# Last-chunk tail: row-major order for the final output matmuls, and split normalisation and stores for the last two row tiles

A Trainium2 kernel in raw Bass, reviewed for correctness before it was run.

## The reference

~~~python
import math
import jax, jax.numpy as jnp
from jax import lax
import numpy as np
D_MODEL = 1024
BATCH = 1
SEQ = 2048
DEPTH = 1
W_A = D_MODEL // 2
CONV_A_WIDTH = 31
DIFF_HEAD_DIM = 64
N_DIFF_HEADS = 4
W_B = N_DIFF_HEADS * 2 * DIFF_HEAD_DIM
W_C = D_MODEL // 2
CONV_C_WIDTH = 3
N_BRANCH = 3
Q_BLOCK = 128
NORM_EPS = 1e-6
SUBLN_EPS = 1e-5
SPLIT_SIZES = (W_A, W_A, W_A,
               W_B, W_B, W_B, W_B,
               W_C, W_C, W_C, W_C,
               N_BRANCH * D_MODEL)
N_IN = sum(SPLIT_SIZES)
SPLIT_IDX = tuple(int(i) for i in np.cumsum(SPLIT_SIZES)[:-1])
kernel_name = "hybrid_conformer_diffattn_shortconv_gated"
def rmsnorm(x, g, eps=NORM_EPS):
    xf = x.astype(jnp.float32)
    y = xf * lax.rsqrt(jnp.mean(xf * xf, axis=-1, keepdims=True) + eps)
    return (y * g.astype(jnp.float32)).astype(x.dtype)
def layernorm(x, g, b, eps=NORM_EPS):
    xf = x.astype(jnp.float32)
    mu = jnp.mean(xf, axis=-1, keepdims=True)
    var = jnp.mean(jnp.square(xf - mu), axis=-1, keepdims=True)
    y = (xf - mu) * lax.rsqrt(var + eps)
    return (y * g.astype(jnp.float32) + b.astype(jnp.float32)).astype(x.dtype)
def causal_depthwise_conv(u, w):
    k, c = w.shape
    return lax.conv_general_dilated(
        u, w[:, None, :].astype(u.dtype), window_strides=(1,), padding=[(k - 1, 0)],
        dimension_numbers=("NWC", "WIO", "NWC"), feature_group_count=c)
def diff_attention(q, k, v, lam):
    b, s, h, _, dh = q.shape
    nb = s // Q_BLOCK
    qf = q.astype(jnp.float32) * (dh ** -0.5)
    kf = k.astype(jnp.float32)
    vf = v.astype(jnp.float32)
    q_blocks = jnp.moveaxis(qf.reshape(b, nb, Q_BLOCK, h, 2, dh), 1, 0)
    starts = jnp.arange(nb, dtype=jnp.int32) * Q_BLOCK
    kpos = jnp.arange(s, dtype=jnp.int32)
    def one_block(args):
        qb, start = args
        scores = jnp.einsum("bqhmd,bkhmd->bhmqk", qb, kf)
        qpos = start + jnp.arange(Q_BLOCK, dtype=jnp.int32)
        causal = kpos[None, :] <= qpos[:, None]
        scores = jnp.where(causal, scores, -jnp.inf)
        p = jax.nn.softmax(scores, axis=-1)
        a = p[:, :, 0] - lam * p[:, :, 1]
        return jnp.einsum("bhqk,bkhe->bqhe", a, vf)
    o = lax.map(one_block, (q_blocks, starts))
    return jnp.moveaxis(o, 0, 1).reshape(b, s, h, 2 * dh)
def setup_inputs(seed: int = 0) -> dict:
    key = jax.random.key(seed)
    ks = jax.random.split(key, 20)
    f32 = jnp.float32
    nrm = lambda k, shape, scale: jax.random.normal(k, shape, f32) * scale
    return {
        "x": jax.random.normal(ks[0], (BATCH, SEQ, D_MODEL), f32),
        "norm_g": 1.0 + nrm(ks[1], (DEPTH, D_MODEL), 0.05),
        "w_in": nrm(ks[2], (DEPTH, D_MODEL, N_IN), D_MODEL ** -0.5),
        "gate_b": nrm(ks[3], (DEPTH, N_BRANCH * D_MODEL), 0.02),
        "conv_a_w": nrm(ks[4], (DEPTH, CONV_A_WIDTH, W_A), CONV_A_WIDTH ** -0.5),
        "conv_a_b": nrm(ks[5], (DEPTH, W_A), 0.02),
        "ln_a_g": 1.0 + nrm(ks[6], (DEPTH, W_A), 0.05),
        "ln_a_b": nrm(ks[7], (DEPTH, W_A), 0.02),
        "w_a_out": nrm(ks[8], (DEPTH, W_A, D_MODEL), W_A ** -0.5),
        "lam_q1": nrm(ks[9], (DEPTH, DIFF_HEAD_DIM), 0.1),
        "lam_k1": nrm(ks[10], (DEPTH, DIFF_HEAD_DIM), 0.1),
        "lam_q2": nrm(ks[11], (DEPTH, DIFF_HEAD_DIM), 0.1),
        "lam_k2": nrm(ks[12], (DEPTH, DIFF_HEAD_DIM), 0.1),
        "subln_g": 1.0 + nrm(ks[13], (DEPTH, 2 * DIFF_HEAD_DIM), 0.05),
        "w_b_out": nrm(ks[14], (DEPTH, W_B, D_MODEL), W_B ** -0.5),
        "conv_c_w": nrm(ks[15], (DEPTH, CONV_C_WIDTH, W_C), CONV_C_WIDTH ** -0.5),
        "w_c_out": nrm(ks[16], (DEPTH, W_C, D_MODEL), W_C ** -0.5),
        "w_o": nrm(ks[17], (DEPTH, D_MODEL, D_MODEL), D_MODEL ** -0.5),
        "final_g": 1.0 + nrm(ks[18], (D_MODEL,), 0.05),
    }
def reference(x, norm_g, w_in, gate_b, conv_a_w, conv_a_b, ln_a_g, ln_a_b, w_a_out,
              lam_q1, lam_k1, lam_q2, lam_k2, subln_g, w_b_out, conv_c_w, w_c_out,
              w_o, final_g):
    b, s, _ = x.shape
    for l in range(DEPTH):
        h = rmsnorm(x, norm_g[l])
        proj = h @ w_in[l].astype(h.dtype)
        (a_val, a_gate, a_z, q, k, v, b_z,
         c_b, c_c, c_x, c_z, gates) = jnp.split(proj, SPLIT_IDX, axis=-1)
        u = a_val * jax.nn.sigmoid(a_gate)
        u = causal_depthwise_conv(u, conv_a_w[l]) + conv_a_b[l].astype(u.dtype)
        u = jax.nn.silu(layernorm(u, ln_a_g[l], ln_a_b[l]))
        y_a = (u * jax.nn.silu(a_z)) @ w_a_out[l].astype(u.dtype)
        lam_init = 0.8 - 0.6 * math.exp(-0.3 * l)
        lam = (jnp.exp(jnp.sum(lam_q1[l].astype(jnp.float32) * lam_k1[l].astype(jnp.float32)))
               - jnp.exp(jnp.sum(lam_q2[l].astype(jnp.float32) * lam_k2[l].astype(jnp.float32)))
               + lam_init)
        qh = q.reshape(b, s, N_DIFF_HEADS, 2, DIFF_HEAD_DIM)
        kh = k.reshape(b, s, N_DIFF_HEADS, 2, DIFF_HEAD_DIM)
        vh = v.reshape(b, s, N_DIFF_HEADS, 2 * DIFF_HEAD_DIM)
        o = diff_attention(qh, kh, vh, lam)
        o = rmsnorm(o, subln_g[l], SUBLN_EPS) * (1.0 - lam_init)
        o = o.reshape(b, s, W_B).astype(x.dtype)
        y_b = (o * jax.nn.silu(b_z)) @ w_b_out[l].astype(o.dtype)
        yc = c_b * causal_depthwise_conv(c_c * c_x, conv_c_w[l])
        y_c = (yc * jax.nn.silu(c_z)) @ w_c_out[l].astype(yc.dtype)
        g = jax.nn.sigmoid(gates + gate_b[l].astype(gates.dtype)).reshape(b, s, N_BRANCH, D_MODEL)
        merged = g[:, :, 0] * y_a + g[:, :, 1] * y_b + g[:, :, 2] * y_c
        x = x + merged @ w_o[l].astype(merged.dtype)
    return rmsnorm(x, final_g)
_drawn_inputs = setup_inputs
def setup_inputs(seed=0):
    import zlib
    import numpy as np
    out = dict(_drawn_inputs(seed))
    spreads = {}
    factors = {'gate_b': 8.0,
     'conv_a_b': 8.0,
     'ln_a_g': 5.205,
     'ln_a_b': 24.757,
     'lam_q1': 30.025,
     'lam_k1': 44.299,
     'lam_k2': 34.584,
     'subln_g': 4.714,
     'lam_q2': 8.0}
    for name, (base, spread) in spreads.items():
        noise = np.random.default_rng([zlib.crc32(name.encode()), seed]).standard_normal(out[name].shape)
        drawn = base * np.exp(spread * noise) if base else spread * noise
        out[name] = __import__('jax').numpy.asarray(drawn.astype(out[name].dtype))
    for name, factor in factors.items():
        out[name] = (out[name] * factor).astype(out[name].dtype)
    return out
~~~

## The kernel before

This version passed the check below.

Parts that the change does not touch are left out, as marked.

~~~python
from contextlib import ExitStack
import concourse.bass as bass
from concourse import mybir
import numpy as np
F32 = mybir.dt.float32
F32R = mybir.dt.float32r
ALU = mybir.AluOpType
ACT = mybir.ActivationFunctionType
AX = mybir.AxisListType
P = 128
D = 1024
SEQ = 2048
CHUNK = 512
NCHUNK = SEQ // CHUNK
NT = CHUNK // P
KT = D // P
H = 4
KB = 4
TAPS_A = 31
TAPS_C = 3
HALO_A = TAPS_A - 1
HALO_C = TAPS_C - 1
HEAD_TILES = 11
Q_, K_, AG, AV, V_, AZ, CC_, BZ, CX, CB, CZ = range(HEAD_TILES)
M_OUT = 8
NORM_EPS = 1e-6
SUBLN_EPS = 1e-5
LAM_INIT = 0.8 - 0.6 * 1.0
MASKED = -(2.0 ** 100)
FLT_MAX = float(np.finfo(np.float32).max)
OMAX = 2.0 ** 64
OSCALE = 2.0 ** -4
QSCALE = 0.125
COL_CW = 0
COL_CB = COL_CW + H * TAPS_A
COL_LG = COL_CB + H
COL_LB = COL_LG + H
COL_CC = COL_LB + H
COL_GB = COL_CC + H * TAPS_C
COL_SG = COL_GB + 3 * M_OUT
COL_NG = COL_SG + 1
COLS = COL_NG + KT
W_SLOTS = 3
W_GA = H * HEAD_TILES
W_MID = W_GA + M_OUT
W_YA = W_MID + 3 * M_OUT
W_FIN = W_YA + M_OUT // 2
WO_T = 8
W_CHUNK = W_FIN + WO_T
PARTS = 6
FIN_SIGNALS = WO_T + 3
SPAN = PARTS * W_CHUNK
END = SPAN * NCHUNK
HEAD_STEPS = PARTS * HEAD_TILES
G_GA = H * HEAD_TILES
G_MID = G_GA + M_OUT
G_YA = G_MID + 4 * M_OUT
G_CHUNK = G_YA + M_OUT
BANK_CHUNK = G_CHUNK // 2
# ... lines 60 to 108 left out
SCORE_AT = 17
SCORE_SPAN = 55
MAX_LAG = (1, 1, 1, 1)
EXP_LAG = (2, 2, 2, 2)
MAX_ODD = (-15, -5, -3, -1)
EXP_ODD = (-14, -4, -1, -1)
WDIFF_LAG = (3, 3, 3, 3)
WEXP_LAG = (4, 4, 4, 4)
SUM_LAG = (5, 5, 5, 5)
SCALE_LAG = (6, 6, 4, 6)
COMB_LAG = (8, 7, 7, 7)
TURN_LAG = (12, 11, 10, 10)
TURN_GAP = (8, 6, 4, 3)
HI_LAG = (0, 0, 0, -1)
LO_LAG = (1, 1, 1, 0)
PV_LAG = (4, 4, 4, 4)
OCOPY_LAG = (5, 5, 5, 5)
CLAMP_LAG = (6, 6, 6, 6)
OSQ_LAG = (7, 7, 7, 7)
OSUM_LAG = (10, 10, 10, 9)
OVAR_LAG = (11, 11, 11, 10)
OPOW_LAG = (11, 11, 11, 11)
OSCALE_LAG = (13, 13, 13, 12)
STORE_LAG = (0, 14, 14, 13)
BACK_LAG = (0, 24, 24, 24)
ZB_LAG = (0, 32, 32, 32)
ZBHI_LAG = (0, 33, 33, 33)
ZBLO_LAG = (0, 34, 34, 34)
DIRECT_SPREAD = (19, 15, 15, 15)
DIRECT_ZB = (19, 16, 16, 16)
DIRECT_HI = (20, 17, 17, 17)
DIRECT_LO = (21, 18, 18, 18)
Q_LO_AT = 3
K_LO_AT = 1
Z_AT = 1
VTURN_AT = 42
VHI_AT = 43
VLO_AT = 44
ZCHI_AT = 69
ZCLO_AT = 70
LN_AT = (408, 408, 408, 414)
LN_CENTER_AT = 2
LN_SQ_AT = 3
LN_ADD_AT = 5
LN_VAR_AT = 10
LN_POW_AT = 10
LN_SPREAD_AT = 13
LN_APPLY_AT = 15
LN_TANH_AT = 18
LN_PROD_AT = 21
ZA_HI_AT = 23
ZA_LO_AT = 24
X_LOAD_AT = (436, 440)
XN_AT = (452, 444, 444, 0)
XS_AT = (468, 460, 460, 0)
XT_LOADS = 4
XT_LOAD_AT = (459, 451, 451, 0)
XT_LOAD_STEP = 6
XRES_STEP = 4
XT_AT = (469, 461, 461, 0)
XT_STEP = 5
XT_HI = 1
XT_LO = 2
GATE_END = PARTS * (W_GA + 1)
MID_STEPS = 3 * PARTS
MID_AT = PARTS * W_MID
YA_AT = PARTS * W_YA
FIN_AT = PARTS * W_FIN
# ... lines 177 to 185 left out
UNITS = [unit_table(c) for c in range(NCHUNK)]
# ... lines 187 to 201 left out
TURNED = [turned_table(c) for c in range(NCHUNK)]
# ... lines 203 to 206 left out
SPARE = 14
# ... lines 208 to 217 left out
STORES = (2 * H - 1) * (NCHUNK - 1)
# ... lines 219 to 238 left out
HEAD_TAPS = (58, 46, 24, 0)
HEADS_FROM = 40
HEADS_TO = 264
AFTER_FROM = 268
DVE_SPLITS = 44
DVE_SPLIT_AT = 3
OPENING_LAG = 2
OPENING = [(r, k - OPENING_LAG * r) for k in range(KT + OPENING_LAG) for r in range(2)
# ... lines 247 to 260 left out
ROOMS = [room_table(c) for c in range(NCHUNK)]
TAPS = [tap_table(c) for c in range(NCHUNK)]
# ... lines 263 to 276 left out
TURN = turn_table()
LAST_O = [TURN["s", c, H - 1, 1] for c in range(NCHUNK)]
def build(nc, x, x_t, w_stream, cols, final_g, lam_v, out, kd, vd, ws, rs):
    with ExitStack() as ctx:
        def sb(name, shape, dt=F32):
            return ctx.enter_context(nc.sbuf_tensor(name, shape, dt))
        def psum(name, shape):
            return ctx.enter_context(nc.psum_tensor(name, shape, F32))
        def sem(name):
            return ctx.enter_context(nc.semaphore(name))
        hT = sb("hT", [P, 2, KT, CHUNK], F32R)
        KM = sb("KM", [P, 2, SEQ], F32R)
        VM = sb("VM", [P, SEQ // P, 2 * P], F32R)
        mTh = KM[:, :, :].rearrange("p m (k n) -> p (m k) n", n=CHUNK)
        mTl = VM[:, :, :].rearrange("p (m k) n -> p m (k n)", m=M_OUT)
        PX = sb("PX", [P, 2, KB, 2, CHUNK])
        xres = PX[:, 1, :, :, :].rearrange("p t m n -> p t (m n)")
        ZA = sb("ZA", [P, 2, KB, CHUNK], F32R)
        QM = ZA[:, 0, 0:2, :]
        AT = ZA[:, 1, :, :].rearrange("p (u a) n -> p u a n", u=2)
        ZB = sb("ZB", [P, 2, KB, CHUNK], F32R)
        ZC = sb("ZC", [P, 2, KB, CHUNK], F32R)
        Wraw = sb("Wraw", [P, 2, D])
        Wp = sb("Wp", [P, W_SLOTS, 2, D], F32R)
        SZA = sb("SZA", [P, H, CHUNK])
        UC = sb("UC", [P, H, CHUNK])
        UA = sb("UA", [P, H * (HALO_A + CHUNK)])
        U4 = UA[:, :].rearrange("p (h n) -> p h n", h=H)
        AS = UA[:, 0:H * CHUNK].rearrange("p (h n) -> p h n", h=H)
        ffull = UA[:, D:2 * D]
        V2 = sb("V2", [P, HALO_C + CHUNK])
        VT = V2[:, 0:CHUNK]
        ACCS = sb("ACCS", [P, 2, CHUNK])
        ACC, ACC2 = ACCS[:, 0, :], ACCS[:, 1, :]
        junk = ACCS[:, :, :].rearrange("p a n -> p (a n)")
        CT = sb("CT", [P, CHUNK])
        lamt = CT[:, 0:256].rearrange("p (a n) -> p a n", n=64)
        Y = sb("Y", [P, CHUNK])
        TG = sb("TG", [P, 2, CHUNK])
        SZB = sb("SZB", [P, CHUNK])
        LT = [SZB[:, :], Y[:, :], ACC2, VT]
# ... lines 318 to 339 left out
        PJ = [psum(f"PJ{b}", [P, CHUNK]) for b in range(2)]
        SC = [psum(f"SC{b}", [P, 2, CHUNK]) for b in range(2)]
        TB = psum("TB", [P, CHUNK])
        OB = psum("OB", [P, CHUNK])
        FIRST_BANKS = [OB, SC[1][:, 1, :]]
        FIN_BANKS = [[SC[0][:, 0, :], SC[0][:, 1, :], SC[1][:, 0, :], SC[1][:, 1, :]],
# ... lines 346 to 368 left out
        osum_done, ovar_ready, opow_done, on_ready, o_spread, zf_ready = (
            sem("osum_done"), sem("ovar_ready"), sem("opow_done"), sem("on_ready"), sem("o_spread"), sem("zf_ready"))
        o_copied, gate_copied, scale_stored = sem("o_copied"), sem("gate_copied"), sem("scale_stored")
        scale_loaded = sem("scale_loaded")
        zb_hi, zb_lo = sem("zb_hi"), sem("zb_lo")
        zcf_ready, zc_hi, zc_lo = sem("zcf_ready"), sem("zc_hi"), sem("zc_lo")
        conv_done, ln_sum, ln_mean, ln_d, ln_sq, ln_sqsum, var_done = (
            sem("conv_done"), sem("ln_sum"), sem("ln_mean"), sem("ln_d"), sem("ln_sq"), sem("ln_sqsum"), sem("var_done"))
        ln_var, ln_pow, ln_diag, ln_bcast, ln_n, ln_tanh = (
            sem("ln_var"), sem("ln_pow"), sem("ln_diag"), sem("ln_bcast"), sem("ln_n"), sem("ln_tanh"))
        zaf_ready, za_hi, za_lo = sem("zaf_ready"), sem("za_hi"), sem("za_lo")
        s_ready, acc_ready, mt_hi, mt_lo = sem("s_ready"), sem("acc_ready"), sem("mt_hi"), sem("mt_lo")
        xsq_done, xvar_ready, xpow_done, x_diag_ready = (
            sem("xsq_done"), sem("xvar_ready"), sem("xpow_done"), sem("x_diag_ready"))
        x_spread_done, h_full, h_hi, h_lo = sem("x_spread_done"), sem("h_full"), sem("h_hi"), sem("h_lo")
        rsq_done, rvar_ready, rpow_done, row_ready = (
            sem("rsq_done"), sem("rvar_ready"), sem("rpow_done"), sem("row_ready"))
        const_pool = sem("const_pool")
        lam_dot, lam_exp = sem("lam_dot"), sem("lam_exp")
        dve_step = sem("dve_step")
        def room(r):
            return PX[:, r // (2 * KB), r // 2 % KB, r % 2, :]
        def probs(c, h, t, j, m):
            return room(ROOMS[c][0][h, t, j, m][0])
        def room_free(eng, done):
            if done is not None:
                eng.wait_ge(comb_done if done[0] == "comb" else t_done, done[1])
        def pair_rooms(c):
            if c > 0:
                return [Wraw[:, 0, k * 2 * P:(k + 1) * 2 * P] for k in range(4)]
            return [room(SPARE + k // 2)[:, k % 2 * 2 * P:(k % 2 + 1) * 2 * P] for k in range(4)]
        OV = Wraw[:, 1, 0:2 * P]
# ... lines 401 to 403 left out
        def merged(m):
            return PX[:, 1, m % 4, m // 4, :]
        def xrow(t):
            return (SZA if t < 2 else UC)[:, 2 * (t % 2):2 * (t % 2) + 2, :].rearrange("p a n -> p (a n)")
        xdiag = SZB
# ... lines 409 to 415 left out
        def weight_used(eng, c, i):
            if i < W_FIN:
                eng.wait_ge(group_done, G_CHUNK * c + last_group(i) + 1)
            elif i < W_CHUNK - 1:
                eng.wait_ge(fin_done, FIN_SIGNALS * c + i - W_FIN + 1)
            else:
                eng.wait_ge(fin_done, FIN_SIGNALS * (c + 1))
        block = ctx.enter_context(nc.Block())
        @block.sync
        def _(sp):
# ... lines 426 to 428 left out
            def store_split(w):
                k = w % W_SLOTS
                sp.wait_ge(w_lo, w + 1)
                sp.dma_start(ws[w, :, :, :], Wp[:, k, :, :].bitcast(F32)).then_inc(w_stored[k], 16)
            def load_split(c, i):
                k, before = weight_slot(c, i), W_CHUNK * c + i - W_SLOTS
# ... lines 435 to 437 left out
                if c == 1:
                    sp.wait_ge(w_stored[i % W_SLOTS], 16 * (i // W_SLOTS + 1))
                sp.dma_start(Wp[:, k, :, :].bitcast(F32), ws[i, :, :, :]).then_inc(w_back[k], 16)
            def load_x(c, t):
                if t < 2:
                    wait(sp, zaf_ready, H * c)
                else:
                    wait(sp, za_lo, H * c)
                sp.dma_start(xrow(t), x[0, c * CHUNK + t * P:c * CHUNK + (t + 1) * P, :]).then_inc(x_loaded[t], 16)
            def load_xt(c, q):
                n = KT // XT_LOADS
# ... lines 449 to 459 left out
            def load_keys(c, h, j):
                if h == 0:
                    sp.wait_ge(fin_done, FIN_SIGNALS * c)
                    sp.wait_ge(k_stored, 16 * H * c)
                else:
# ... lines 465 to 467 left out
            def load_values(c, h, j):
                if h == 0:
                    sp.wait_ge(fin_done, FIN_SIGNALS * c)
                    sp.wait_ge(v_stored, 16 * H * c)
                else:
# ... lines 473 to 480 left out
            def store_values(c, h):
                sp.wait_ge(tb_free, TURN["v", c, h] + 1)
                sp.dma_start(vd[h, :, NT * c:NT * (c + 1), :],
                             VM[:, NT * c:NT * (c + 1), :].bitcast(F32)).then_inc(v_stored, 16)
            def store_rows(c, t):
                sp.wait_ge(row_ready, NT * c + t + 1)
                sp.dma_start(out[0, c * CHUNK + t * P:c * CHUNK + (t + 1) * P, :], xres[:, t, :]
                             ).then_inc(out_stored, 16)
            for t in range(NT):
                load_x(0, t)
# ... lines 491 to 501 left out
            for c in range(NCHUNK):
                for p in range(SPAN):
# ... lines 504 to 535 left out
                    if p == LN_AT[c] + LN_POW_AT + 1:
                        sp.wait_ge(var_done, c + 1)
                        sp.dma_start(ffull, final_g[0:1, :].to_broadcast([P, D])).then_inc(f_loaded, 16)
                    if c < NCHUNK - 1:
                        if p == X_LOAD_AT[0]:
                            load_x(c + 1, 0)
                            load_x(c + 1, 1)
                        if p == X_LOAD_AT[1]:
                            load_x(c + 1, 2)
                            load_x(c + 1, 3)
                        for q in range(XT_LOADS):
                            if p == XT_LOAD_AT[c] + XT_LOAD_STEP * q:
                                load_xt(c + 1, q)
                    for t in range(NT):
                        if p == FIN_AT + 5 + XRES_STEP * t:
                            load_xres(c, t)
            for t in range(NT):
                store_rows(NCHUNK - 1, t)
            sp.wait_ge(out_stored, 16 * NT * NCHUNK)
            sp.wait_ge(k_stored, 16 * H * (NCHUNK - 1))
            sp.wait_ge(scale_stored, 16 * STORES)
            sp.wait_ge(v_stored, 16 * H * (NCHUNK - 1))
        @block.tensor
        def _(pe):
            def weight_ready(c, i):
                if c == 0:
                    pe.wait_ge(w_lo, i + 1)
                else:
                    k, w = weight_slot(c, i), W_CHUNK * c + i
                    pe.wait_ge(w_back[k], 16 * (w // W_SLOTS - (W_CHUNK - 1 - k) // W_SLOTS))
            def project(c, r, i, ktiles, rhs, lo, hi, off=0):
                slot = weight_slot(c, i)
                for n in range(lo, hi):
                    k, q = divmod(n, 3)
# ... lines 570 to 572 left out
                if hi == 3 * ktiles:
                    mm.then_inc(group_done, 1)
            def free_bank(c, r):
                if r == 1:
                    wait(pe, fin_freed, 8 * c)
                if c > 0 or r > 3:
                    wait(pe, pj_free[bank(r)], bank_use(c, r))
            def opening_part(p):
                for n in range(4 * p, 4 * p + 4):
# ... lines 582 to 587 left out
                    project(0, r, r, KT, hT, 3 * k + q, 3 * k + q + 1)
            def row_part(c, r, i, part):
                if part == 0:
                    weight_ready(c, i)
                    free_bank(c, r)
                project(c, r, i, KT, hT, 4 * part, 4 * part + 4)
            def y_part(c, m, g, i, part, off):
                r = y_group(m, g)
                if part == 0:
                    weight_ready(c, i)
                    free_bank(c, r)
                    if m == 0 and g == 1:
                        pe.wait_ge(zb_lo, 2 * H * (c + 1))
                    if m == 0 and g == 2:
                        pe.wait_ge(zc_lo, H * (c + 1))
                    if m == 0 and g == 0:
                        pe.wait_ge(za_lo, H * (c + 1))
                project(c, r, i, KB, (ZA, ZB, ZC)[g], 4 * part, 4 * part + 4, off)
            def fin_part(c, i, part):
                half, w = i // 4, W_FIN + i
                if part == 0:
                    weight_ready(c, w)
                    if half == 0:
                        pe.wait_ge(mt_lo, M_OUT * c + 2 * (i + 1))
                    if i == 0:
                        for k in range(2):
                            pe.wait_ge(sc_free[k], units_before(c + 1) // 2)
                    if i == 4:
                        pe.wait_ge(ln_var, c + 1)
                        pe.wait_ge(pj_free[0], BANK_CHUNK * (c + 1))
                for n in range(4 * part, 4 * part + 4):
                    t, kk, q = n // 6, n // 3 % 2, n % 3
                    k = 2 * (i % 4) + kk
                    if i == 4 and n in (12, 18):
                        pe.wait_ge(fin_freed, 8 * c + t - 1)
                    mm = pe.matmul(FIN_BANKS[half][t], (mTl if q == 1 else mTh)[:, k, t * P:(t + 1) * P],
                                   Wp[:, weight_slot(c, w), 1 if q == 2 else 0, kk * CHUNK:(kk + 1) * CHUNK],
                                   start=(k == 0 and q == 0), stop=(k == KT - 1 and q == 2))
                    if n % PARTS == PARTS - 1 and (i == WO_T - 1 or t == NT - 1):
                        mm.then_inc(fin_done, 1)
            def spread_scales(c):
                if c > 0:
                    pe.wait_ge(tb_free, LAST_O[c - 1] + 1)
                    pe.wait_ge(ln_n, H * c)
                for t in range(NT):
                    pe.wait_ge(x_diag_ready, NT * c + t + 1)
                    mm = pe.matmul(TB[:, t * P:(t + 1) * P], onesf[:, :], xdiag[:, t * P:(t + 1) * P],
                                   start=True, stop=True)
                mm.then_inc(x_spread_done, 1)
            def scores(c, h, t, j):
                pair = [(t, j), divmod(t * (c + 1) + j + 1, c + 1)]
                if t == 0 and j == 0:
                    for r in (head_group(h, K_), head_group(h, Q_)):
                        pe.wait_ge(pj_free[bank(r)], bank_use(c, r) + 1)
                    wait(pe, fin_freed, 8 * c)
                for t, j in pair:
                    if t == 0 and j < c:
                        pe.wait_ge(k_loaded[j], 16 * (loads_before(c, h, j) + 1))
                    wait(pe, sc_free[score_slot(c, h, t, j)], score_use(c, h, t, j))
                for t, j in pair:
                    k, w = score_slot(c, h, t, j), width(c, t, j)
                    for n, (ql, kl) in enumerate(((0, 0), (0, 1), (1, 0))):
                        for m in range(2):
                            rows = slice(64 * m, 64 * m + 64)
                            mm = pe.matmul(SC[k][:, m, 0:w], QM[rows, ql, t * P:(t + 1) * P],
                                           KM[rows, kl, j * CHUNK:j * CHUNK + w], start=(n == 0),
                                           stop=(n == 2))
                    mm.then_inc(qk_done, 1)
            def turn_a(c, h, q, j, g):
                pe.wait_ge(comb_done, unit(c, h, 2 * q + 1, j) + 1)
                wait(pe, tb_free, TURN["u", c, h, q, j, g])
                for n, (b, i) in enumerate(turned_blocks(c, q, j, g)):
                    mm = pe.transpose(TB[:, n * P:(n + 1) * P],
                                      probs(c, h, 2 * q + i, j, 0)[:, b * P:(b + 1) * P], identf[:, :])
                mm.then_inc(t_done, 1)
            def times_v(c, h, q, j, g):
                n = pair_at(c, h, q)
# ... lines 665 to 667 left out
                if first:
                    wait(pe, ob_free, n)
                    if h == 0 and q == 0:
                        wait(pe, fin_freed, 8 * c)
                    if q == 0:
                        pe.wait_ge(tb_free, TURN["v", c, h] + 1)
# ... lines 674 to 683 left out
                pe.matmul(O2[:, 0, d1], lo1, AT[:, u % 2, 0, a1], start=False, stop=False)
                pe.matmul(O2[:, 0, :], lo, AT[:, u % 2, 0, a0], start=False, stop=last).then_inc(pv_done, 1)
            def sum_squares(c, h, q):
                squares = pair_rooms(c)[1]
                pe.wait_ge(osq_done, pair_at(c, h, q) + 1)
                wait(pe, tb_free, TURN["o", c, h, q])
                for i in range(2):
                    mm = pe.matmul(TB[:, i:i + 1], squares[:, i * P:(i + 1) * P], onesf[:, 0:1], start=True, stop=True)
                mm.then_inc(osum_done, 1)
            def spread_o(c, h, q):
                pe.wait_ge(on_ready, pair_at(c, h, q) + 1)
                wait(pe, tb_free, TURN["s", c, h, q])
                for i in range(2):
                    mm = pe.transpose(TB[:, i * P:(i + 1) * P], ost[:, 5, i:i + 1].to_broadcast([P, P]), identf[:, :])
                mm.then_inc(o_spread, 1)
            def turn_values(c, h):
                r = head_group(h, V_)
                pe.wait_ge(pj_free[bank(r)], bank_use(c, r) + 1)
                wait(pe, tb_free, TURN["v", c, h])
                for b in range(NT):
                    mm = pe.transpose(TB[:, b * P:(b + 1) * P], VT[:, b * P:(b + 1) * P], identf[:, :])
                mm.then_inc(v_turned, 1)
            def ln_means(c):
                pe.wait_ge(ln_sum, c + 1)
                pe.wait_ge(tb_free, LAST_O[c] + 1)
                pe.matmul(TB[:, :], onesn[:, :], Y[:, :], start=True, stop=True).then_inc(ln_mean, 1)
            def ln_vars(c):
                pe.wait_ge(ln_sqsum, 3 * (c + 1))
                pe.wait_ge(ob_free, 2 * H * (c + 1))
                for t in range(NT):
                    mm = pe.matmul(OB[:, t:t + 1], AS[:, 0, t * P:(t + 1) * P], onesn[:, 0:1], start=True, stop=True)
                mm.then_inc(var_done, 1)
            def ln_spread(c):
                pe.wait_ge(ln_diag, c + 1)
# ... lines 718 to 721 left out
            for c in range(NCHUNK):
                if c > 0:
                    pe.wait_ge(h_lo, KT * (c + 1))
                for p in range(SPAN):
                    for h in range(H):
# ... lines 727 to 762 left out
        def _(act):
# ... lines 764 to 847 left out
            def turned_hi(c, h, q, j, g):
# ... lines 849 to 851 left out
                if h == 0 and q == 0 and j == 0:
                    wait(act, group_done, G_CHUNK * c)
                act.activation(AT[:, u % 2, 0, 0:w], TB[:, 0:w], ACT.Copy).then_inc(at_hi, 1)
            def o_copy(c, h, q):
                n, r = pair_at(c, h, q), head_group(h, BZ)
                wait(act, zf_ready, n)
                act.wait_ge(pj_free[bank(r)], bank_use(c, r) + 1)
                act.activation(pair_rooms(c)[2], SZB[:, 2 * P * q:2 * P * (q + 1)], ACT.Copy).then_inc(gate_copied, 1)
                act.wait_ge(pv_done, turned(c, h, q, c, q) + 1)
                act.activation(pair_rooms(c)[0], O2[:, 0, :], ACT.Copy).then_inc(o_copied, 1)
            def o_square(c, h, q):
                squares = pair_rooms(c)[1]
                act.wait_ge(o_ready, pair_at(c, h, q) + 1)
                act.activation(squares, squares, ACT.Square, scale=OSCALE).then_inc(osq_done, 1)
            def store_scales(c, h, q):
                act.wait_ge(on_ready, pair_at(c, h, q) + 1)
# ... lines 868 to 874 left out
            def zb_hi_pair(c, h, q):
                act.wait_ge(zf_ready, pair_at(c, h, q) + 1)
                if q == 0 and h == 0:
                    wait(act, group_done, G_CHUNK * c)
                act.activation(ZB[:, 0, h, 2 * P * q:2 * P * (q + 1)], pair_rooms(c)[3], ACT.Copy).then_inc(zb_hi, 1)
            def zc_hi_part(c, h):
                act.wait_ge(zcf_ready, head_at(c, h) + 1)
                if h == 0:
                    wait(act, group_done, G_CHUNK * c)
                act.activation(ZC[:, 0, h, :], CT[:, :], ACT.Copy).then_inc(zc_hi, 1)
            def gate(c, m, g):
                r = gate_group(m, g)
# ... lines 887 to 897 left out
            def ln_square(c, h):
                act.wait_ge(ln_d, H * c + h + 1)
                act.activation(AS[:, h, :], UC[:, h, :], ACT.Square).then_inc(ln_sq, 1)
            def ln_tanh_part(c, h):
                act.wait_ge(ln_n, H * c + h + 1)
                if h == 0:
                    act.wait_ge(zc_lo, H * (c + 1))
                    act.wait_ge(zb_lo, 2 * H * (c + 1))
                act.activation(LT[h], UC[:, h, :], ACT.Tanh, scale=0.5).then_inc(ln_tanh, 1)
            def za_hi_part(c, h):
                act.wait_ge(zaf_ready, H * c + h + 1)
                act.activation(ZA[:, 0, h, :], UC[:, h, :], ACT.Copy).then_inc(za_hi, 1)
            def merged_hi(c, m):
                act.wait_ge(acc_ready, M_OUT * c + m + 1)
                if m == 0 and c < NCHUNK - 1:
                    act.wait_ge(k_stored, 16 * H * (c + 1))
                act.activation(mTh[:, m, :], merged(m), ACT.Copy, scale=0.5).then_inc(mt_hi, 1)
            def row_square(c, t):
                act.wait_ge(fin_freed, 8 * c + NT + t + 1)
                wait(act, rsq_done, NT * c + t)
                act.activation(junk, xres[:, t, :], ACT.Square, accum_out=rst[:, 0, t:t + 1]).then_inc(rsq_done, 1)
            for t in range(NT):
                x_square(0, t)
# ... lines 921 to 975 left out
                    for h in range(H):
                        if p == LN_AT[c] + LN_SQ_AT + h:
                            ln_square(c, h)
                        if p == LN_AT[c] + LN_TANH_AT + h:
                            ln_tanh_part(c, h)
                        if p == LN_AT[c] + ZA_HI_AT + 2 * h:
                            za_hi_part(c, h)
                    for t in range(NT):
                        if c > 0 and p == 1 + t:
                            row_square(c - 1, t)
                        if c + 1 < NCHUNK and p == XN_AT[c] + 2 * t:
                            x_square(c + 1, t)
                    k, r = divmod(p - XT_AT[c] - XT_HI, XT_STEP)
                    if c + 1 < NCHUNK and r == 0 and 0 <= k < KT:
                        x_hi(c + 1, k)
            for t in range(NT):
                row_square(NCHUNK - 1, t)
        @block.gpsimd
        def _(pool):
            def split_lo(w):
                k = w % W_SLOTS
                pool.wait_ge(w_hi, w + 1)
                pool.tensor_tensor(Wp[:, k, 1, :], Wraw[:, w % 2, :], Wp[:, k, 0, :].bitcast(F32),
                                   ALU.subtract).then_inc(w_lo, 1)
            def x_power(c, t):
                pool.wait_ge(xvar_ready, NT * c + t + 1)
                pool.tensor_tensor(xst[:, 4, t:t + 1], xst[:, 2, t:t + 1], nhalf[:, 0:1], ALU.pow).then_inc(xpow_done, 1)
            def row_power(c, t):
                pool.wait_ge(rvar_ready, NT * c + t + 1)
                pool.tensor_tensor(rst[:, 4, t:t + 1], rst[:, 2, t:t + 1], nhalf[:, 0:1], ALU.pow).then_inc(rpow_done, 1)
            def o_power(c, h, q):
                pool.wait_ge(ovar_ready, pair_at(c, h, q) + 1)
# ... lines 1008 to 1019 left out
            def za_lo_part(c, h):
                pool.wait_ge(za_hi, H * c + h + 1)
                pool.tensor_tensor(ZA[:, 1, h, :], UC[:, h, :], ZA[:, 0, h, :].bitcast(F32),
                                   ALU.subtract).then_inc(za_lo, 1)
            pool.memset(identf[:, :], 0.0).then_inc(const_pool, 1)
            pool.memset(onesf[:, :], 1.0).then_inc(const_pool, 1)
# ... lines 1026 to 1063 left out
        def _(dve):
            steps = {"n": 0}
            tap_done = {}
            def step(ins):
                ins.then_inc(dve_step, 1)
                steps["n"] += 1
                dve.wait_ge(dve_step, steps["n"])
            def clamp(st, t, ready):
                step(dve.tensor_scalar(st[:, 1, t:t + 1], st[:, 0, t:t + 1], 1.0 / D, NORM_EPS, ALU.mult, ALU.add))
                dve.tensor_scalar(st[:, 3, t:t + 1], st[:, 1, t:t + 1], FLT_MAX, None, ALU.is_le)
                dve.tensor_scalar(st[:, 2, t:t + 1], st[:, 1, t:t + 1], FLT_MAX, None, ALU.min).then_inc(ready, 1)
            def split_lo(w):
                k = w % W_SLOTS
# ... lines 1077 to 1099 left out
            def x_lo(c, k):
                dve.wait_ge(h_full, KT * c + k + 1)
                dve.wait_ge(h_hi, KT * c + k + 1)
                dve.tensor_tensor(hT[:, 1, k, :], xt(c, k), hT[:, 0, k, :].bitcast(F32),
                                  ALU.subtract).then_inc(h_lo, 1)
# ... lines 1105 to 1113 left out
            def weight_diff(c, h, t):
                J = c + 1
# ... lines 1116 to 1121 left out
            def scale_factors(c, h, t):
                J = c + 1
# ... lines 1124 to 1205 left out
            def tile(c, h, idx):
# ... lines 1207 to 1219 left out
                elif idx == AV:
# ... lines 1221 to 1223 left out
                    dve.scalar_tensor_tensor(out=U4[:, h, HALO_A:], in0=TG[:, 1, :], scalar=1.0, in1=src[:, :],
                                             op0=ALU.add, op1=ALU.mult).then_inc(pj_free[b], 1)
                    dve.wait_ge(pj_free[b], use + 1)
                    dve.tensor_scalar(haloA[:, h, :], U4[:, h, CHUNK:CHUNK + HALO_A], 1.0, None, ALU.mult)
                elif idx == AZ:
                    dve.scalar_tensor_tensor(out=SZA[:, h, :], in0=TG[:, 1, :], scalar=1.0, in1=src[:, :],
                                             op0=ALU.add, op1=ALU.mult).then_inc(pj_free[b], 1)
                elif idx == CC_:
                    wait(dve, zc_lo, head_at(c, h))
# ... lines 1233 to 1250 left out
                elif idx == CZ:
                    dve.scalar_tensor_tensor(out=CT[:, :], in0=TG[:, 0, :], scalar=1.0, in1=src[:, :],
                                             op0=ALU.add, op1=ALU.mult).then_inc(pj_free[b], 1)
                    dve.wait_ge(pj_free[b], use + 1)
                    dve.scalar_tensor_tensor(out=CT[:, :], in0=Y[:, :], scalar=0.5, in1=CT[:, :],
                                             op0=ALU.mult, op1=ALU.mult).then_inc(zcf_ready, 1)
            def conv_tap(c, h, k):
# ... lines 1258 to 1272 left out
                if k == TAPS_A - 1:
                    dve.wait_ge(dve_step, tap_done[k])
                    dve.tensor_tensor(UC[:, h, :], ACC, ACC2, ALU.add).then_inc(conv_done, 1)
                    if h >= 2:
                        sum_heads(c, h)
# ... lines 1278 to 1292 left out
            def ln_add_square(c, h):
                dve.wait_ge(ln_sq, H * c + h + 1)
                wait(dve, ln_sqsum, 3 * c + h - 1)
                dve.tensor_tensor(AS[:, 0, :], AS[:, 0, :], AS[:, h, :], ALU.add).then_inc(ln_sqsum, 1)
            def ln_clamp(c):
                dve.wait_ge(var_done, c + 1)
                step(dve.tensor_scalar(lnst[:, 0, :], OB[:, 0:NT], NORM_EPS, None, ALU.add))
                dve.tensor_scalar(lnst[:, 2, :], lnst[:, 0, :], FLT_MAX, None, ALU.is_le)
                dve.tensor_scalar(lnst[:, 1, :], lnst[:, 0, :], FLT_MAX, None, ALU.min).then_inc(ln_var, 1)
            def ln_scale(c):
                dve.wait_ge(ln_pow, c + 1)
# ... lines 1304 to 1308 left out
            def ln_apply(c, h):
# ... lines 1310 to 1313 left out
                dve.tensor_scalar(UC[:, h, :], UC[:, h, :], col[:, COL_LG + h:COL_LG + h + 1],
                                  col[:, COL_LB + h:COL_LB + h + 1], ALU.mult, ALU.add).then_inc(ln_n, 1)
            def ln_product(c, h):
                dve.wait_ge(ln_tanh, H * c + h + 1)
# ... lines 1318 to 1322 left out
            def product(c, m, g):
# ... lines 1324 to 1338 left out
                dve.scalar_tensor_tensor(out=dst, in0=gate_src, scalar=1.0, in1=PJ[b][:, :],
                                         op0=ALU.add, op1=ALU.mult).then_inc(pj_free[b], 1)
                if g != 1:
                    dve.wait_ge(pj_free[b], bank_use(c, r) + 1)
                    if g == 2:
                        y = y_group(m, 1)
                        dve.wait_ge(pj_free[bank(y)], bank_use(c, y) + 1)
                    dve.tensor_tensor(merged(m), merged(m), CT[:, :], ALU.add).then_inc(
                        acc_ready if g == 0 else s_ready, 1)
            def merged_lo(c, m):
                if m == 0 and c < NCHUNK - 1:
                    dve.wait_ge(v_stored, 16 * H * (c + 1))
                dve.wait_ge(mt_hi, M_OUT * c + m + 1)
                dve.scalar_tensor_tensor(out=mTl[:, m, :], in0=merged(m), scalar=0.5, in1=mTh[:, m, :].bitcast(F32),
                                         op0=ALU.mult, op1=ALU.subtract).then_inc(mt_lo, 1)
            def add_rows(c, half, t):
                dve.wait_ge(fin_done, FIN_SIGNALS * c + (4 if half == 0 else WO_T + t))
                if half == 0:
                    dve.wait_ge(xres_loaded[t], 16 * (c + 1))
                dst = xres[:, t, half * CHUNK:(half + 1) * CHUNK]
                dve.tensor_tensor(dst, dst, FIN_BANKS[half][t], ALU.add).then_inc(fin_freed, 1)
            def row_clamp(c, t):
                dve.wait_ge(rsq_done, NT * c + t + 1)
                clamp(rst, t, rvar_ready)
            def row_scale(c, t):
                if t == 0:
                    dve.wait_ge(f_loaded, 16 * (c + 1))
                dve.wait_ge(rpow_done, NT * c + t + 1)
                dve.wait_ge(rvar_ready, NT * c + t + 1)
                step(dve.tensor_tensor(rst[:, 5, t:t + 1], rst[:, 4, t:t + 1], rst[:, 3, t:t + 1], ALU.mult))
                dve.scalar_tensor_tensor(out=xres[:, t, :], in0=xres[:, t, :], scalar=rst[:, 5, t:t + 1],
                                         in1=ffull, op0=ALU.mult, op1=ALU.mult).then_inc(row_ready, 1)
            x_clamp(0, 0)
            for t in range(1, NT):
# ... lines 1373 to 1465 left out
                            row_clamp(c - 1, t)
                        if c > 0 and p == 4 + t:
                            row_scale(c - 1, t)
                        if c + 1 < NCHUNK and p == XN_AT[c] + 2 * t + 1:
                            x_clamp(c + 1, t)
                        if c + 1 < NCHUNK and p == XN_AT[c] + 2 * t + 4:
                            x_diag(c + 1, t)
                        if p == FIN_AT + 25:
                            add_rows(c, 0, t)
                    k, r = divmod(p - XT_AT[c], XT_STEP)
                    if c + 1 < NCHUNK and r == 0 and 0 <= k < KT:
                        x_full(c + 1, k)
                    k, r = divmod(p - XT_AT[c] - XT_LO, XT_STEP)
                    if c + 1 < NCHUNK and r == 0 and 0 <= k < KT:
                        x_lo(c + 1, k)
            for n in range(NT + 2):
                if n < NT:
                    add_rows(NCHUNK - 1, 1, n)
                if n > 0 and n <= NT:
                    row_clamp(NCHUNK - 1, n - 1)
                if n > 1:
                    row_scale(NCHUNK - 1, n - 2)
def pack_weights(w_in, w_a, w_b, w_c, w_o):
    tiles = []
    def in_tile(c0):
        return w_in[:, c0:c0 + P].reshape(KT, P, P).transpose(1, 0, 2).reshape(P, D)
    def y_tile(w, m):
        return w[:, m * P:(m + 1) * P].reshape(KB, P, P).transpose(1, 0, 2).reshape(P, KB * P)
    a_val, a_gate, a_z, q, k, v, b_z, c_b, c_c, c_x, c_z, gates = [512 * i for i in range(12)]
    for h in range(H):
        for c0 in (q, k, a_gate, a_val, v, a_z, c_c, b_z, c_x, c_b, c_z):
            tiles.append(in_tile(c0 + h * P))
    for m in range(M_OUT):
        tiles.append(in_tile(gates + m * P))
    for m in range(M_OUT):
        tiles.append(in_tile(gates + D + m * P))
        tiles.append(in_tile(gates + 2 * D + m * P))
# ... lines 1503 to 1518 left out
def kernel(**inputs):
# ... lines 1520 to 1531 left out
    args = [nc.dram_tensor(k, a.shape, F32, kind="ExternalInput").ap() for k, a in arrays.items()]
    args.append(nc.dram_tensor("out", (1, SEQ, D), F32, kind="ExternalOutput").ap())
    kd = nc.dram_tensor("keys", (H, P, 2, SEQ), F32, kind="Internal").ap()
    vd = nc.dram_tensor("values", (H, P, SEQ // P, 2 * P), F32, kind="Internal").ap()
    ws = nc.dram_tensor("split_weights", (W_CHUNK, P, 2, D), F32, kind="Internal").ap()
    rs = nc.dram_tensor("output_scales", (STORES, 2, P), F32, kind="Internal").ap()
# ... lines 1538 to 1541 left out
~~~

## The change

The change shortens the tail of the last chunk. The last two `w_o` weight tiles are consumed row tile by row tile, so the first rows finish their accumulation early and the vector engine can begin adding them while the tensor engine works on later rows. For row tiles 2 and 3, the first 512 columns are squared and multiplied by `final_g` ahead of time. After the last matmul only the second half has to be squared. The final scaling is shared between the scalar and vector engines, and each half is stored as soon as it is ready.

~~~diff
--- before.py
+++ after.py
@@ -380,8 +380,9 @@
         s_ready, acc_ready, mt_hi, mt_lo = sem("s_ready"), sem("acc_ready"), sem("mt_hi"), sem("mt_lo")
         xsq_done, xvar_ready, xpow_done, x_diag_ready = (
             sem("xsq_done"), sem("xvar_ready"), sem("xpow_done"), sem("x_diag_ready"))
         x_spread_done, h_full, h_hi, h_lo = sem("x_spread_done"), sem("h_full"), sem("h_hi"), sem("h_lo")
+        half_square, factor_ready, half_scaled = sem("half_square"), sem("factor_ready"), sem("half_scaled")
         rsq_done, rvar_ready, rpow_done, row_ready = (
             sem("rsq_done"), sem("rvar_ready"), sem("rpow_done"), sem("row_ready"))
         const_pool = sem("const_pool")
         lam_dot, lam_exp = sem("lam_dot"), sem("lam_exp")
@@ -548,11 +549,18 @@
                                 load_xt(c + 1, q)
                     for t in range(NT):
                         if p == FIN_AT + 5 + XRES_STEP * t:
                             load_xres(c, t)
-            for t in range(NT):
-                store_rows(NCHUNK - 1, t)
-            sp.wait_ge(out_stored, 16 * NT * NCHUNK)
+            c = NCHUNK - 1
+            for t in (0, 1):
+                store_rows(c, t)
+            for t in (2, 3):
+                rows = out[0, c * CHUNK + t * P:c * CHUNK + (t + 1) * P, :]
+                sp.wait_ge(half_scaled, t - 1)
+                sp.dma_start(rows[:, 0:CHUNK], xres[:, t, 0:CHUNK]).then_inc(out_stored, 16)
+                sp.wait_ge(row_ready, NT * c + t + 1)
+                sp.dma_start(rows[:, CHUNK:D], xres[:, t, CHUNK:D]).then_inc(out_stored, 16)
+            sp.wait_ge(out_stored, 16 * (NT * NCHUNK + 2))
             sp.wait_ge(k_stored, 16 * H * (NCHUNK - 1))
             sp.wait_ge(scale_stored, 16 * STORES)
             sp.wait_ge(v_stored, 16 * H * (NCHUNK - 1))
         @block.tensor
@@ -604,8 +612,11 @@
                         pe.wait_ge(za_lo, H * (c + 1))
                 project(c, r, i, KB, (ZA, ZB, ZC)[g], 4 * part, 4 * part + 4, off)
             def fin_part(c, i, part):
                 half, w = i // 4, W_FIN + i
+                if c == NCHUNK - 1 and i >= WO_T - 2:
+                    last_rows_part(c, i, part)
+                    return
                 if part == 0:
                     weight_ready(c, w)
                     if half == 0:
                         pe.wait_ge(mt_lo, M_OUT * c + 2 * (i + 1))
@@ -623,8 +634,19 @@
                     mm = pe.matmul(FIN_BANKS[half][t], (mTl if q == 1 else mTh)[:, k, t * P:(t + 1) * P],
                                    Wp[:, weight_slot(c, w), 1 if q == 2 else 0, kk * CHUNK:(kk + 1) * CHUNK],
                                    start=(k == 0 and q == 0), stop=(k == KT - 1 and q == 2))
                     if n % PARTS == PARTS - 1 and (i == WO_T - 1 or t == NT - 1):
+                        mm.then_inc(fin_done, 1)
+            def last_rows_part(c, i, part):
+                for n in range(24 * (i - WO_T + 2) + 4 * part, 24 * (i - WO_T + 2) + 4 * part + 4):
+                    t, a, kk, q = n // 12, n // 6 % 2, n // 3 % 2, n % 3
+                    k, w = KT - 4 + 2 * a + kk, W_FIN + WO_T - 2 + a
+                    if n in (0, 6):
+                        weight_ready(c, w)
+                    mm = pe.matmul(FIN_BANKS[1][t], (mTl if q == 1 else mTh)[:, k, t * P:(t + 1) * P],
+                                   Wp[:, weight_slot(c, w), 1 if q == 2 else 0, kk * CHUNK:(kk + 1) * CHUNK],
+                                   start=False, stop=(k == KT - 1 and q == 2))
+                    if n % 12 == 11:
                         mm.then_inc(fin_done, 1)
             def spread_scales(c):
                 if c > 0:
                     pe.wait_ge(tb_free, LAST_O[c - 1] + 1)
@@ -987,10 +1009,23 @@
                             x_square(c + 1, t)
                     k, r = divmod(p - XT_AT[c] - XT_HI, XT_STEP)
                     if c + 1 < NCHUNK and r == 0 and 0 <= k < KT:
                         x_hi(c + 1, k)
-            for t in range(NT):
-                row_square(NCHUNK - 1, t)
+            c = NCHUNK - 1
+            for t in (2, 3):
+                act.wait_ge(fin_freed, 8 * c + NT)
+                act.activation(junk[:, 0:CHUNK], xres[:, t, 0:CHUNK], ACT.Square, accum_out=xst[:, 0, t:t + 1]
+                               ).then_inc(half_square, 1)
+            for t in (0, 1):
+                row_square(c, t)
+            for t in (2, 3):
+                act.wait_ge(fin_freed, 8 * c + NT + t + 1)
+                act.activation(junk[:, CHUNK:D], xres[:, t, CHUNK:D], ACT.Square, accum_out=rst[:, 0, t:t + 1]
+                               ).then_inc(rsq_done, 1)
+            for t in (2, 3):
+                act.wait_ge(factor_ready, t - 1)
+                act.activation(xres[:, t, 0:CHUNK], xrow(t)[:, 0:CHUNK], ACT.Copy, scale=rst[:, 5, t:t + 1]
+                               ).then_inc(half_scaled, 1)
         @block.gpsimd
         def _(pool):
             def split_lo(w):
                 k = w % W_SLOTS
@@ -1351,9 +1386,9 @@
                 dve.wait_ge(mt_hi, M_OUT * c + m + 1)
                 dve.scalar_tensor_tensor(out=mTl[:, m, :], in0=merged(m), scalar=0.5, in1=mTh[:, m, :].bitcast(F32),
                                          op0=ALU.mult, op1=ALU.subtract).then_inc(mt_lo, 1)
             def add_rows(c, half, t):
-                dve.wait_ge(fin_done, FIN_SIGNALS * c + (4 if half == 0 else WO_T + t))
+                dve.wait_ge(fin_done, FIN_SIGNALS * c + (4 if half == 0 else WO_T - (c == NCHUNK - 1) + t))
                 if half == 0:
                     dve.wait_ge(xres_loaded[t], 16 * (c + 1))
                 dst = xres[:, t, half * CHUNK:(half + 1) * CHUNK]
                 dve.tensor_tensor(dst, dst, FIN_BANKS[half][t], ALU.add).then_inc(fin_freed, 1)
@@ -1477,15 +1512,42 @@
                         x_full(c + 1, k)
                     k, r = divmod(p - XT_AT[c] - XT_LO, XT_STEP)
                     if c + 1 < NCHUNK and r == 0 and 0 <= k < KT:
                         x_lo(c + 1, k)
-            for n in range(NT + 2):
-                if n < NT:
-                    add_rows(NCHUNK - 1, 1, n)
-                if n > 0 and n <= NT:
-                    row_clamp(NCHUNK - 1, n - 1)
-                if n > 1:
-                    row_scale(NCHUNK - 1, n - 2)
+            c = NCHUNK - 1
+            def last_clamp(t):
+                dve.wait_ge(rsq_done, NT * c + t + 1)
+                step(dve.scalar_tensor_tensor(out=rst[:, 1, t:t + 1], in0=rst[:, 0, t:t + 1], scalar=1.0 / D,
+                                              in1=xst[:, 1, t:t + 1], op0=ALU.mult, op1=ALU.add))
+                dve.tensor_scalar(rst[:, 3, t:t + 1], rst[:, 1, t:t + 1], FLT_MAX, None, ALU.is_le)
+                dve.tensor_scalar(rst[:, 2, t:t + 1], rst[:, 1, t:t + 1], FLT_MAX, None, ALU.min).then_inc(rvar_ready, 1)
+            def last_scale(t):
+                dve.wait_ge(rpow_done, NT * c + t + 1)
+                dve.wait_ge(rvar_ready, NT * c + t + 1)
+                dve.tensor_tensor(rst[:, 5, t:t + 1], rst[:, 4, t:t + 1], rst[:, 3, t:t + 1], ALU.mult
+                                  ).then_inc(factor_ready, 1)
+                dve.wait_ge(factor_ready, t - 1)
+                dve.scalar_tensor_tensor(out=xres[:, t, CHUNK:D], in0=xres[:, t, CHUNK:D], scalar=rst[:, 5, t:t + 1],
+                                         in1=ffull[:, CHUNK:D], op0=ALU.mult, op1=ALU.mult).then_inc(row_ready, 1)
+            dve.wait_ge(f_loaded, 16 * (c + 1))
+            dve.wait_ge(za_lo, H * (c + 1))
+            dve.wait_ge(fin_freed, 8 * c + NT)
+            dve.wait_ge(half_square, 2)
+            for t in (2, 3):
+                dve.tensor_tensor(xrow(t)[:, 0:CHUNK], xres[:, t, 0:CHUNK], ffull[:, 0:CHUNK], ALU.mult)
+                dve.tensor_scalar(xst[:, 1, t:t + 1], xst[:, 0, t:t + 1], 1.0 / D, NORM_EPS, ALU.mult, ALU.add)
+            add_rows(c, 1, 0)
+            row_clamp(c, 0)
+            add_rows(c, 1, 1)
+            row_scale(c, 0)
+            row_clamp(c, 1)
+            add_rows(c, 1, 2)
+            row_scale(c, 1)
+            last_clamp(2)
+            add_rows(c, 1, 3)
+            last_scale(2)
+            last_clamp(3)
+            last_scale(3)
 def pack_weights(w_in, w_a, w_b, w_c, w_o):
     tiles = []
     def in_tile(c0):
         return w_in[:, c0:c0 + P].reshape(KT, P, P).transpose(1, 0, 2).reshape(P, D)
~~~

## The check

The check is the build for the chip, then a run in the instruction-level simulator with its race detector on. The run must end, and the outputs must be finite and agree with the reference within bounds. The ways it can end:

A. it passes
B. a data race: two accesses to the same memory (SBUF, PSUM or DRAM) that nothing orders, a PSUM bank conflict among them
C. a semaphore race: a wait that different increments can meet, or an increment or clear that is not ordered with a wait and can change what the wait sees
D. deadlock or hang: instructions wait on each other for ever, whether the build finds the cycle, the simulator stops, or the run times out
E. NaN or inf turns up in an output or on the way
F. wrong values: finite, but they differ from the reference by more than the check allows
G. a read of memory that was never written or still holds another tile's data, or an access out of bounds
H. the build refuses the kernel: no space, an operand or instruction that the hardware rules do not allow, or a check of the builder such as low-precision accumulation
I. the chip stops the program with an error

## The review, before the run

**Matmul order.** `last_rows_part` covers n = 0..47 over i = 6 and 7, with `k = KT - 4 + 2 * a + kk` giving 4..7 and `w = W_FIN + 6 + a`. These are the same products as before. `start=False` is right because i = 4 opened each bank. `stop` falls on n % 12 == 11, the signalled matmul.

**fin_done.** In the last chunk i = 0..5 give 6 signals and the new part gives 4, so 10 instead of 11. `add_rows` waits for `WO_T - 1 + t` = 7..10, which matches. Earlier chunks still give 11. No visible wait asks for 44.

**Weights.** Tiles 6 and 7 must now be resident together, with three slots available. Loading tile 7 waits for tile 4, which is signal 5 and comes before the new part. There is no cycle, and `weight_ready` is called at n = 0 and n = 6.

**fin_freed.** Half 0 gives 8c+4 and half 1 gives 8c+5..8c+8. The scalar engine's waits of `8 * c + NT` and `8 * c + NT + t + 1` match.

**Vector prologue.** It waits for `half_square` 2, which needs only the half-0 adds, so it cannot deadlock. `za_lo` 16 is the full count. It covers the Pool reads of `UC`, and through `za_hi` the scalar engine's reads. `f_loaded` 64 covers `ffull`.

**Statistics.** `xst[:, 0, t]` was last read by `x_clamp` in chunk 2, before the `fin_freed` increments. `last_clamp` reads `xst[:, 1, t]` after `rsq_done`, which follows a `fin_freed` increment issued after that write. The sum is s1/D + (s0/D + eps), which is correct. `rst[:, 5]` is waited on through `factor_ready` before its use as a scalar.

**Stores.** `half_scaled` 1 and 2 and `row_ready` NT*c+3 and NT*c+4 match. `out_stored` receives 12 + 2 + 4 = 18 stores, equal to NT*NCHUNK + 2. The scalar engine's write of `xres[:, t, 0:CHUNK]` follows all reads through `factor_ready`. The vector write is to the other half.

**PSUM.** The vector engine reads bank t while later matmuls write banks t+1 onward. The signal sits on the last matmul of each bank.

**junk, write after write.** `junk` is scratch that `row_square` and the new tail squares overwrite. `row_square` protects it with `wait(act, rsq_done, NT * c + t)`. The statistics columns differ per t, so that wait has no visible purpose except to finish the previous write of `junk`.

The new writes, in order:
- Half squares for t = 2 and t = 3 both write `junk[:, 0:CHUNK]`. Both wait for the same `fin_freed` value, `8 * c + NT`. Nothing waits for `half_square` 1 between them, so the second wait adds no order.
- `row_square(c, 0)` needs `fin_freed` 8c+5, which the vector engine issues after `half_square` 2. Ordered.
- `row_square(c, 1)` has its own `rsq_done` wait.
- The second half for t = 2 needs 8c+7, issued after `row_clamp(c, 1)` has seen `rsq_done` NT*c+2. Ordered.
- The second half for t = 3 needs 8c+8, issued after `last_clamp(2)`. Ordered.

Only the first pair is open. The data is never read, so values cannot suffer. A race detector that wants the first write complete before the second starts would still report two scalar-engine writes to the same 512 columns. Engine order alone may not count, as the explicit wait in `row_square` and the many `step` waits suggest. This place deserves the least trust. The remaining doubt is whether the detector accepts write-after-write on one in-order engine.

**Numerics and build.** (x·g)·factor replaces (x·factor)·g, a rounding difference only. `ACT.Copy` with a `[P, 1]` scale fits the Trainium skill's ScalarE page, which allows per-partition pointers. All operands start at partition 0. Three more semaphores should fit.

Chances: A 0.36, B 0.54, C 0.02, D 0.02, E 0.01, F 0.02, G 0.01, H 0.02, I 0.00.

Forecast: B

## The result

The version failed with a data race.

~~~text
RaceCondition: Single-core race (core 0)
WRITE(ACCS) without proper synchronization with prior op WRITE(ACCS) which is Activation instruction #1296, but this WRITE is only synchronized with Activation instructions through #1295.
Prior Instruction I-17126 : ACT Activation wait:S[fin_freed]>=28 out=[dt.float32@ACCS_set:[[1024, 128], [1, 512]], dt.float32@xst_set+2:[[24, 128], [1, 1]]] in=[dt.float32@PX_set+6144:[[8192, 128], [1, 512]], 0, 1, 0] func=ActivationFunctionType.Square  update:S[half_square]++1
Current Instruction I-17128 : ACT Activation wait:S[fin_freed]>=28 out=[dt.float32@ACCS_set:[[1024, 128], [1, 512]], dt.float32@xst_set+3:[[24, 128], [1, 1]]] in=[dt.float32@PX_set+7168:[[8192, 128], [1, 512]], 0, 1, 0] func=ActivationFunctionType.Square  update:S[half_square]++1
~~~

## The repair

A later version passed the same check. Against the failing version:

~~~diff
--- before.py
+++ after.py
@@ -1007,23 +1007,25 @@
                             row_square(c - 1, t)
                         if c + 1 < NCHUNK and p == XN_AT[c] + 2 * t:
                             x_square(c + 1, t)
                     k, r = divmod(p - XT_AT[c] - XT_HI, XT_STEP)
                     if c + 1 < NCHUNK and r == 0 and 0 <= k < KT:
                         x_hi(c + 1, k)
             c = NCHUNK - 1
             for t in (2, 3):
                 act.wait_ge(fin_freed, 8 * c + NT)
-                act.activation(junk[:, 0:CHUNK], xres[:, t, 0:CHUNK], ACT.Square, accum_out=xst[:, 0, t:t + 1]
+                act.activation(ACCS[:, t - 2, :], xres[:, t, 0:CHUNK], ACT.Square, accum_out=xst[:, 0, t:t + 1]
                                ).then_inc(half_square, 1)
+            act.wait_ge(half_square, 2)
             for t in (0, 1):
                 row_square(c, t)
             for t in (2, 3):
+                act.wait_ge(rsq_done, NT * c + t)
                 act.wait_ge(fin_freed, 8 * c + NT + t + 1)
                 act.activation(junk[:, CHUNK:D], xres[:, t, CHUNK:D], ACT.Square, accum_out=rst[:, 0, t:t + 1]
                                ).then_inc(rsq_done, 1)
             for t in (2, 3):
                 act.wait_ge(factor_ready, t - 1)
                 act.activation(xres[:, t, 0:CHUNK], xrow(t)[:, 0:CHUNK], ACT.Copy, scale=rst[:, 5, t:t + 1]
                                ).then_inc(half_scaled, 1)
         @block.gpsimd
         def _(pool):
~~~

## Which parts matter

Each of these was run through the same check:

- only the part of the repair at lines 1016 to 1018 (from `act.activation(junk[:, 0:CHUNK], xres[:, t, 0:CHUNK], ACT.Square, accu`) of the failing version: passed the check
- only the part of the repair at lines 1021 to 1021 (from `act.wait_ge(fin_freed, 8 * c + NT + t + 1)`) of the failing version: failed with a data race, as before

## Why

**The lines.** The scalar engine's new tail runs this for t = 2 and then t = 3:

`act.wait_ge(fin_freed, 8 * c + NT)`
`act.activation(junk[:, 0:CHUNK], xres[:, t, 0:CHUNK], ACT.Square, accum_out=xst[:, 0, t:t + 1]`

`junk` is a flat view of `ACCS`, so both instructions write the same 512 columns of every partition. The `accum_out` columns differ, but the discarded square output does not.

**The arithmetic.** With c = 3 and NT = 4 the wait is 8·3 + 4 = 28, which is the `fin_freed>=28` printed on both instructions. `xres` starts 4096 elements into a row of `PX`, and each t covers 1024. So t = 2 reads at 4096 + 2048 = 6144 and t = 3 at 7168. Those are the two printed offsets, and `xst_set+2` and `xst_set+3` agree. The pair is therefore the two trips of this loop.

**Why no wait orders them.** The increments that bring `fin_freed` to 28 come from the vector engine's `add_rows(c, 0, t)`. In the vector engine's code these stand before `dve.wait_ge(half_square, 2)`. A scalar engine that has seen 28 has learned nothing about its own square for t = 2. The second wait asks for the same value, so it adds nothing. This is what the message says: the prior write is Activation instruction #1296, and the current one is synchronized only through #1295. For these two activations the detector does not count issue order on the scalar engine as completion.

The first square does increment `half_square`, but the scalar engine never waits on it. Only the vector engine does.

**What the repair does.**
- `ACCS[:, t - 2, :]` sends t = 2 to the first half of `ACCS` and t = 3 to the second. The two writes no longer overlap. This removes the conflict itself and does not merely quiet the report.
- `act.wait_ge(half_square, 2)` stands before the `row_square` calls, which write all of `junk`. By the code, `row_square(c, 0)` already waits for `fin_freed` 8·3 + 5 = 29. The vector engine gives that only after `dve.wait_ge(half_square, 2)`, so the added wait looks redundant.
- `act.wait_ge(rsq_done, NT * c + t)` precedes the second-half squares. It has nothing to do with the fault.

**What the runs decide.** The part at lines 1016 to 1018 takes in the new destination and the inserted `half_square` wait. It passed alone. The `rsq_done` line alone failed as before, because it stands after the offending pair.

The passing run had no `rsq_done` wait in the last square loop. The order through the vector engine is therefore enough for the check there: `fin_freed` 31 follows `row_clamp(c, 1)`, which waited for `rsq_done` 14. `fin_freed` 32 follows `last_clamp(2)`, which waited for 15.

**Not settled.** The new destination was not run without the `half_square` wait. Keeping `junk[:, 0:CHUNK]` and adding `act.wait_ge(half_square, 1)` before the t = 3 square would order the pair by the code, but that is not run.

## On a chip

Wrong values from this pair are unlikely on a chip: in the tail code shown nothing reads the squares left in `junk`, and the sums go to different columns of `xst`. This rests on the code. The Trainium skill's PSUM page calls the ScalarE queue strict FIFO, but nothing shown says how two overlapping writes by that engine land when no wait stands between them, so the checker's objection is the only harm shown.

## The review in hindsight

The review named the exact pair and the right letter. The deciding step was to list every write to `junk` in order and ask what orders each with the one before. That led to "Both wait for the same `fin_freed` value, `8 * c + NT`" and "the second wait adds no order".

It also used the old code well. It read `wait(act, rsq_done, NT * c + t)` in `row_square` as a guard on scratch memory, and saw that the new loop has no wait on `half_square` 1 between its two writes.

Its finding that the second-half squares are ordered through the vector engine was confirmed: the part of the repair without the `rsq_done` wait passed. Its finding for `row_square(c, 0)` was not tested apart, because the passing part also adds a `half_square` wait.

It left 0.36 on a pass because it was unsure whether the detector accepts write after write on one in-order engine. The message settles that, with no wait between the two, it does not.

## What to carry to other kernels

An output that nobody reads is still a write. When an instruction is kept only for its accumulator output, list every use of its scratch destination and find a completion wait between each overlapping pair, on the same engine too. When a guarded helper such as `row_square` is replaced by inline copies, carry over its wait or show which other wait now does its work. Two trips that wait for the same semaphore value are not ordered with each other by that wait; give them separate scratch, or a wait on the first trip's own increment.
